# Gate chunk order and on-chip storage of the last four gate chunks between the projection and the branch merge

A Trainium2 kernel in Tile, reviewed for correctness before it was run.

## The reference

~~~python
import math
import jax, jax.numpy as jnp
from jax import lax
import numpy as np
D_MODEL = 2048
BATCH = 1
SEQ = 256
DEPTH = 1
HEAD_DIM = 128
H_A = 4
H_B = 6
H_C = 6
N_HEADS = H_A + H_B + H_C
H_SOFT = H_B + H_C
MIX_WIDTH = N_HEADS * HEAD_DIM
N_BRANCH = 3
D_FF = -(-(8 * D_MODEL) // (3 * 256)) * 256
Q_BLOCK = 128
MOBA_BLOCK = 256
MOBA_TOPK = 3
MOBA_Q_CHUNK = 32
DILATIONS = ((128, 1), (512, 4), (2048, 16))
BAND_BLOCK = 128
N_BUCKETS = 32
MAX_DISTANCE = 2048
RMS_EPS = 1e-6
NEG_INF = -1e30
kernel_name = 'hybrid_sb_moba_dilated_block'
def rmsnorm(x, g):
    xf = x.astype(jnp.float32)
    y = xf * lax.rsqrt(jnp.mean(xf * xf, axis=-1, keepdims=True) + RMS_EPS)
    return (y * g.astype(jnp.float32)).astype(x.dtype)
def t5_bucket(dist):
    max_exact = N_BUCKETS // 2
    d = jnp.maximum(dist, 0)
    df = jnp.maximum(d, 1).astype(jnp.float32)
    large = max_exact + (jnp.log(df / max_exact) / math.log(MAX_DISTANCE / max_exact)
                         * (N_BUCKETS - max_exact)).astype(jnp.int32)
    large = jnp.minimum(large, N_BUCKETS - 1)
    return jnp.where(d < max_exact, d, large)
def stick_breaking_attention(q, k, v):
    B, H, S, hd = q.shape
    scale = hd ** -0.5
    kpos = jnp.arange(S)
    def block(i):
        t0 = i * Q_BLOCK
        qb = lax.dynamic_slice_in_dim(q, t0, Q_BLOCK, axis=2)
        z = jnp.einsum('bhqd,bhkd->bhqk', qb, k).astype(jnp.float32) * scale
        qpos = t0 + jnp.arange(Q_BLOCK)
        past = kpos[None, :] < qpos[:, None]
        log_beta = jax.nn.log_sigmoid(z)
        log_1mb = jnp.where(past, jax.nn.log_sigmoid(-z), 0.0)
        after = lax.cumsum(log_1mb, axis=3, reverse=True) - log_1mb
        w = jnp.where(past, jnp.exp(log_beta + after), 0.0)
        return jnp.einsum('bhqk,bhkd->bhqd', w.astype(v.dtype), v)
    out = lax.map(block, jnp.arange(S // Q_BLOCK))
    return jnp.moveaxis(out, 0, 2).reshape(B, H, S, hd)
def moba_attention(q, k, v, bias_table):
    B, H, S, hd = q.shape
    nb = -(-S // MOBA_BLOCK)
    s_pad = nb * MOBA_BLOCK
    pad = ((0, 0), (0, 0), (0, s_pad - S), (0, 0))
    kp, vp = jnp.pad(k, pad), jnp.pad(v, pad)
    kblk = kp.reshape(B, H, nb, MOBA_BLOCK, hd)
    vblk = vp.reshape(B, H, nb, MOBA_BLOCK, hd)
    scale = hd ** -0.5
    bias_hb = bias_table.T.astype(jnp.float32)
    n_sel = min(MOBA_TOPK, nb - 1)
    own_blk = jnp.arange(S) // MOBA_BLOCK
    if n_sel > 0:
        kmean = jnp.mean(kblk, axis=3)
        gate = jnp.einsum('bhsd,bhnd->bhsn', q, kmean).astype(jnp.float32)
        fully_past = jnp.arange(nb)[None, :] < own_blk[:, None]
        gate = jnp.where(fully_past, gate, NEG_INF)
        _, sel = lax.top_k(gate, n_sel)
        sel_ok = sel < own_blk[:, None]
    b_idx = jnp.arange(B)[:, None, None, None]
    h_idx = jnp.arange(H)[None, :, None, None]
    in_blk = jnp.arange(MOBA_BLOCK)
    def chunk(i):
        t0 = i * MOBA_Q_CHUNK
        qc = lax.dynamic_slice_in_dim(q, t0, MOBA_Q_CHUNK, axis=2)
        tq = t0 + jnp.arange(MOBA_Q_CHUNK)
        b0 = (t0 // MOBA_BLOCK) * MOBA_BLOCK
        k_own = lax.dynamic_slice_in_dim(kp, b0, MOBA_BLOCK, axis=2)
        v_own = lax.dynamic_slice_in_dim(vp, b0, MOBA_BLOCK, axis=2)
        dist = tq[:, None] - (b0 + in_blk)[None, :]
        l_own = jnp.einsum('bhqd,bhkd->bhqk', qc, k_own).astype(jnp.float32) * scale
        l_own = jnp.where(dist >= 0, l_own + bias_hb[:, t5_bucket(dist)], NEG_INF)
        if n_sel == 0:
            p = jax.nn.softmax(l_own, axis=-1).astype(v.dtype)
            return jnp.einsum('bhqk,bhkd->bhqd', p, v_own)
        sc = lax.dynamic_slice_in_dim(sel, t0, MOBA_Q_CHUNK, axis=2)
        ok = lax.dynamic_slice_in_dim(sel_ok, t0, MOBA_Q_CHUNK, axis=2)
        k_sel = kblk[b_idx, h_idx, sc]
        v_sel = vblk[b_idx, h_idx, sc]
        dist_sel = tq[:, None, None] - (sc[..., None] * MOBA_BLOCK + in_blk)
        l_sel = jnp.einsum('bhqd,bhqnkd->bhqnk', qc, k_sel).astype(jnp.float32) * scale
        l_sel = l_sel + bias_hb[h_idx[..., None], t5_bucket(dist_sel)]
        n_past = n_sel * MOBA_BLOCK
        l_sel = jnp.where(ok[..., None], l_sel, NEG_INF).reshape(B, H, MOBA_Q_CHUNK, n_past)
        p = jax.nn.softmax(jnp.concatenate([l_sel, l_own], axis=-1), axis=-1).astype(v.dtype)
        o = jnp.einsum('bhqk,bhqkd->bhqd', p[..., :n_past],
                       v_sel.reshape(B, H, MOBA_Q_CHUNK, n_past, hd))
        return o + jnp.einsum('bhqk,bhkd->bhqd', p[..., n_past:], v_own)
    out = lax.map(chunk, jnp.arange(S // MOBA_Q_CHUNK))
    return jnp.moveaxis(out, 0, 2).reshape(B, H, S, hd)
def dilated_attention(q, k, v, bias_table):
    B, H, S, hd = q.shape
    scale = hd ** -0.5
    bb = BAND_BLOCK
    qi = jnp.arange(bb)[:, None]
    kj = jnp.arange(2 * bb)[None, :]
    delta = qi + bb - kj
    outs, lses = [], []
    for window, r in DILATIONS:
        span = window // r
        L = S // r
        nb = -(-L // bb)
        Lp = nb * bb
        def to_sub(t):
            t = t.reshape(B, H, L, r, hd).swapaxes(2, 3)
            return jnp.pad(t, ((0, 0), (0, 0), (0, 0), (0, Lp - L), (0, 0)))
        def band(t):
            t = jnp.pad(to_sub(t), ((0, 0), (0, 0), (0, 0), (bb, 0), (0, 0))).reshape(B, H, r, nb + 1, bb, hd)
            return jnp.concatenate([t[:, :, :, :-1], t[:, :, :, 1:]], axis=4)
        qs = to_sub(q).reshape(B, H, r, nb, bb, hd)
        kb, vb = band(k), band(v)
        key_idx = (jnp.arange(nb)[:, None, None] - 1) * bb + kj[None]
        mask = (delta >= 0) & (delta <= span) & (key_idx >= 0)
        bias = jnp.transpose(bias_table[t5_bucket(delta * r)], (2, 0, 1)).astype(jnp.float32)
        logits = jnp.einsum('bhrnqd,bhrnkd->bhrnqk', qs, kb).astype(jnp.float32) * scale
        logits = jnp.where(mask, logits + bias[:, None, None], NEG_INF)
        m = jnp.max(logits, axis=-1, keepdims=True)
        p = jnp.exp(logits - m)
        den = jnp.sum(p, axis=-1, keepdims=True)
        o = jnp.einsum('bhrnqk,bhrnkd->bhrnqd', (p / den).astype(v.dtype), vb)
        lse = (m + jnp.log(den))[..., 0]
        def from_sub(t):
            t = t.reshape((B, H, r, Lp) + t.shape[5:])[:, :, :, :L]
            return jnp.swapaxes(t, 2, 3).reshape((B, H, S) + t.shape[4:])
        outs.append(from_sub(o))
        lses.append(from_sub(lse))
    w = jax.nn.softmax(jnp.stack(lses, axis=0), axis=0)
    return jnp.einsum('gbhs,gbhsd->bhsd', w.astype(v.dtype), jnp.stack(outs, axis=0))
def hybrid_layer(x, g_mix, w_in, q_gain, k_gain, w_branch, w_out, g_ffn, w_gu, w_down, rel_bias):
    B, S, _ = x.shape
    h = rmsnorm(x, g_mix)
    proj = h @ w_in
    qkv = proj[..., :3 * MIX_WIDTH].reshape(B, S, 3, N_HEADS, HEAD_DIM)
    qkv = jnp.transpose(qkv, (2, 0, 3, 1, 4))
    q, k, v = qkv[0], qkv[1], qkv[2]
    gates = jax.nn.sigmoid(proj[..., 3 * MIX_WIDTH:].astype(jnp.float32)).astype(x.dtype)
    gates = gates.reshape(B, S, N_BRANCH, D_MODEL)
    o_a = stick_breaking_attention(q[:, :H_A], k[:, :H_A], v[:, :H_A])
    qn = rmsnorm(q[:, H_A:], q_gain[:, None, :])
    kn = rmsnorm(k[:, H_A:], k_gain[:, None, :])
    o_b = moba_attention(qn[:, :H_B], kn[:, :H_B], v[:, H_A:H_A + H_B], rel_bias[:, :H_B])
    o_c = dilated_attention(qn[:, H_B:], kn[:, H_B:], v[:, H_A + H_B:], rel_bias[:, H_B:])
    def flat(o):
        return jnp.transpose(o, (0, 2, 1, 3)).reshape(B, S, -1)
    ea, eb = H_A * HEAD_DIM, (H_A + H_B) * HEAD_DIM
    merged = (gates[:, :, 0] * (flat(o_a) @ w_branch[:ea])
              + gates[:, :, 1] * (flat(o_b) @ w_branch[ea:eb])
              + gates[:, :, 2] * (flat(o_c) @ w_branch[eb:]))
    x = x + merged @ w_out
    h2 = rmsnorm(x, g_ffn)
    gu = h2 @ w_gu
    x = x + (jax.nn.silu(gu[..., :D_FF]) * gu[..., D_FF:]) @ w_down
    return x
def setup_inputs(seed: int = 0) -> dict:
    key = jax.random.key(seed)
    ks = jax.random.split(key, 11)
    def nrm(k, shape, s):
        return jax.random.normal(k, shape, jnp.float32) * s
    return {
        'x': nrm(ks[0], (BATCH, SEQ, D_MODEL), 1.0),
        'g_mix': 1.0 + nrm(ks[1], (DEPTH, D_MODEL), 0.02),
        'w_in': nrm(ks[2], (DEPTH, D_MODEL, 3 * MIX_WIDTH + N_BRANCH * D_MODEL), D_MODEL ** -0.5),
        'q_gain': 1.0 + nrm(ks[3], (DEPTH, H_SOFT, HEAD_DIM), 0.02),
        'k_gain': 1.0 + nrm(ks[4], (DEPTH, H_SOFT, HEAD_DIM), 0.02),
        'w_branch': nrm(ks[5], (DEPTH, MIX_WIDTH, D_MODEL), (MIX_WIDTH / N_BRANCH) ** -0.5),
        'w_out': nrm(ks[6], (DEPTH, D_MODEL, D_MODEL), D_MODEL ** -0.5),
        'g_ffn': 1.0 + nrm(ks[7], (DEPTH, D_MODEL), 0.02),
        'w_gu': nrm(ks[8], (DEPTH, D_MODEL, 2 * D_FF), D_MODEL ** -0.5),
        'w_down': nrm(ks[9], (DEPTH, D_FF, D_MODEL), D_FF ** -0.5),
        'rel_bias': nrm(ks[10], (N_BUCKETS, H_SOFT), 0.5),
    }
def reference(x, g_mix, w_in, q_gain, k_gain, w_branch, w_out, g_ffn, w_gu, w_down, rel_bias):
    for l in range(DEPTH):
        x = hybrid_layer(x, g_mix[l], w_in[l], q_gain[l], k_gain[l], w_branch[l], w_out[l],
                         g_ffn[l], w_gu[l], w_down[l], rel_bias)
    return x
_drawn_inputs = setup_inputs
def setup_inputs(seed=0):
    import zlib
    import numpy as np
    out = dict(_drawn_inputs(seed))
    spreads = {}
    factors = {'g_mix': 5.4, 'q_gain': 8.0, 'k_gain': 8.0, 'g_ffn': 4.011}
    for name, (base, spread) in spreads.items():
        noise = np.random.default_rng([zlib.crc32(name.encode()), seed]).standard_normal(out[name].shape)
        drawn = base * np.exp(spread * noise) if base else spread * noise
        out[name] = __import__('jax').numpy.asarray(drawn.astype(out[name].dtype))
    for name, factor in factors.items():
        out[name] = (out[name] * factor).astype(out[name].dtype)
    return out
~~~

## The kernel before

This version passed the check below.

Parts that the change does not touch are left out, as marked.

~~~python
from contextlib import ExitStack
import numpy as np
import concourse.bass as bass
import concourse.tile as tile
from concourse import mybir
from concourse._compat import with_exitstack
F32 = mybir.dt.float32
F32R = mybir.dt.float32r
U16 = mybir.dt.uint16
AF = mybir.ActivationFunctionType
ALU = mybir.AluOpType
AX = mybir.AxisListType
PSUM = bass.MemoryType.PSUM
DRAM = bass.MemoryType.DRAM
P = 128
D = 2048
S = 256
NT = S // P
KT = D // P
HD = 128
H_A, H_B, H_C = 4, 6, 6
NH = H_A + H_B + H_C
H_SOFT = H_B + H_C
D_FF = 5632
NF = D_FF // P
NB = 512
EPS = 1e-6
SCALE = HD ** -0.5
N_BUCKETS = 32
MAX_DISTANCE = 2048
NEG = -1e30
NDIST = 3 * P
PAR_AT = (0, KT, 2 * KT, 2 * KT + H_SOFT, 2 * KT + 2 * H_SOFT)
NPAR = PAR_AT[-1]
def distance_tables():
# ... lines 36 to 46 left out
    extra = np.concatenate([np.tile(causal, (H_B, 1)), np.tile(dilated, (H_C, 1))])
    return onehot, extra.astype(np.float32)
@with_exitstack
def hybrid_block(ctx: ExitStack, tc: tile.TileContext, x, rel_bias, w_in, w_branch, w_out, w_gu, w_down, xT, gains,
# ... lines 51 to 54 left out
    consts = ctx.enter_context(tc.tile_pool(name="consts", bufs=1))
    small = ctx.enter_context(tc.tile_pool(name="small", bufs=2))
    acc = ctx.enter_context(tc.tile_pool(name="acc", bufs=2, space=PSUM))
    tr = ctx.enter_context(tc.tile_pool(name="tr", bufs=2, space=PSUM))
    pat = ExitStack()
    att = pat.enter_context(tc.tile_pool(name="att", bufs=1, space=PSUM))
    dram = ctx.enter_context(tc.tile_pool(name="dram", bufs=1, space=DRAM))
    consts.tile([P, 344], F32, name="fill")
    par = consts.tile([P, NPAR], F32, name="par")
    nc.scalar.dma_start(par, gains)
    g1, g2, q_gain, k_gain = (par[:, a:b] for a, b in zip(PAR_AT, PAR_AT[1:]))
    ident = consts.tile([P, P], F32, name="ident")
    nc.gpsimd.memset(ident, 0.0)
    tc.keep_in_program_order(nc.gpsimd.affine_select(out=ident, in_=ident, compare_op=ALU.not_equal, fill=1.0, base=0,
                                                     pattern=[[-1, P]], channel_multiplier=1))
    def pool(stack, name, side, bufs=1):
        return stack.enter_context(tc.tile_pool(name=name, bufs=bufs, side=side, reuse_waits="tile"))
    h2_stack, ph1, pm, pgx = ExitStack(), ExitStack(), ExitStack(), ExitStack()
    LINE = 512
    pool(ctx, "rim", "right").tile([P, (LINE - 32) // 4], F32, name="rim")
# ... lines 75 to 77 left out
    def half_kb(dt=F32):
        return scratch.tile([P, NB], dt, name="sc")
    turn = ["ps", "qs"]
    def banks():
        turn.reverse()
        return [acc.tile([P, NB], F32, name=turn[1]) for _ in range(2)]
# ... lines 84 to 89 left out
    def raw_weights(w, row0, c, col0):
        raw = wpool.tile([P, 2, NB], F32, name="w_raw", bufs=4)
# ... lines 92 to 101 left out
    def weights(w, row0, k0, nk, col0):
        for c in range(k0, nk, 2):
            raw = raw_weights(w, row0, c, col0)[0]
            hi = wpool.tile([P, 2, NB], F32R, name="w_hi")
            lo = wpool.tile([P, 2, NB], F32R, name="w_lo")
# ... lines 107 to 144 left out
    def rsqrt_mean(dst, ss, n, cols, engine=nc.vector):
        v = small.tile([P, cols], F32, name=f"rs_v{cols}")
        engine.tensor_scalar(v, ss, 1.0 / n, EPS, op0=ALU.mult, op1=ALU.add)
        y = small.tile([P, cols], F32, name=f"rs_y{cols}")
        nc.scalar.activation(y, v, AF.Ln)
        nc.scalar.activation(y, y, AF.Exp, scale=-0.5)
        t = small.tile([P, cols], F32, name=f"rs_t{cols}")
        for it in range(2):
            engine.tensor_mul(t, y, y)
            engine.tensor_mul(t, t, v)
            engine.tensor_scalar(t, t, -0.5, 1.5, op0=ALU.mult, op1=ALU.add)
            engine.tensor_mul(dst if it else y, y, t)
    def transpose4(src):
        pt = tr.tile([P, 4, P], F32, name="tr")
# ... lines 159 to 161 left out
    class Columns:
        def __init__(self, pl, name, nk):
            self.hi, self.lo = (pl.tile([P, nk, S], F32R, name=f"{name}_{n}") for n in ("hi", "lo"))
# ... lines 165 to 177 left out
    SUM_AT = {3: (1, 0), 5: (1, 1), 6: (0, 0), 7: (0, 1)}
    class Sums:
# ... lines 180 to 184 left out
        def place(self, pl, c):
            self.s[c] = [pl.tile([P, 4, S], F32R, name=f"{self.name}_s{n}{c}") for n in ("hi", "lo")]
        def put_sums(self, c, t0, t1, whole=None):
            sums(t0, t1)
            if whole is not None:
                split(*self.s[c], whole)
            else:
                for t, a in enumerate((t0, t1)):
                    split(*[x[:, :, t * P:(t + 1) * P] for x in self.s[c]], a)
        def form(self, f, c, j):
# ... lines 195 to 198 left out
    class Chunks(Sums):
# ... lines 200 to 205 left out
        def place(self, pl, c):
            if c in self.wc:
                super().place(pl, c)
                self.t[c] = [[pl.tile(sh, F32R, name=f"{self.name}_{t}{n}{c}") for n in ("hi", "lo")]
                             for t, sh in enumerate(([P, 4, P], [P, 2, P]))]
            else:
                self.t[c] = [pl.tile([P, 4, S], F32R, name=f"{self.name}_{n}{c}") for n in ("hi", "lo")]
        def put(self, c, t, src, pin=False):
            if c in self.wc:
                split(*self.t[c][t], src[:, 2:4] if t else src, pin)
            else:
                split(*[x[:, :, t * P:(t + 1) * P] for x in self.t[c]], src, pin)
        def plain(self, t, k):
            c, i = k // 4, k % 4
            if c in self.wc:
                return [x[:, i - 2 if t else i] for x in self.t[c][t]]
            return [x[:, i, t * P:(t + 1) * P] for x in self.t[c]]
    class Both(Sums):
# ... lines 224 to 226 left out
    WC = (0, 1)
    def load(w, k, col0, pl=None, pin=False):
        raw = pl.tile([P, 2, NB], F32, name="g_raw", bufs=6 if pl is gx else 4) if pl else wpool.tile([P, 2, NB], F32, name="w_raw", bufs=4)
        (nc.sync.dma_start if w is w_down and not pin else fetch)(raw, w[k * P:(k + 2) * P, col0:col0 + NB].rearrange("(k p) n -> p k n", p=P))
        return raw
    def parts(src):
        hi = wpool.tile([P, 2, NB], F32R, name="w_hi")
        lo = wpool.tile([P, 2, NB], F32R, name="w_lo")
# ... lines 235 to 242 left out
    def snapshot(ps):
        sb = half_kb()
        nc.scalar.copy(sb, ps)
        return sb
# ... lines 247 to 251 left out
    def begin_pair(acts, w, colA, colB):
        b11, b12 = (quarter(acts, w, 0, col0) for col0 in (colA, colB))
        p11 = [parts(b) for b in b11]
        u = [gx.tile([P, 2, NB], F32, name="u") for _ in acts.wc]
# ... lines 256 to 259 left out
    def project_pair(acts, w, colA, colB, begun=None, nxt=None):
        cols = (colA, colB)
        X, Y = banks()
        Z, V = others()
        def form(ps, f, srcs, start, stop, split=False):
            for i, c in enumerate(acts.wc):
                wh, wl = srcs[i] if split else parts(srcs[i])
                for j in range(2):
                    product(ps, *acts.form(f, c, j), wh[:, j], wl[:, j], start and i + j == 0,
                            stop and i + j == len(acts.wc))
        def rest(n, k, p0, p1, start=False, stop=False, raw=None):
            wh, wl = parts(raw or load(w, k, cols[n]))
            for t, ps in ((1, p1), (0, p0)):
                for j in range(2):
                    product(ps, *acts.plain(t, k + j), wh[:, j], wl[:, j], bool(start and t == 1 and j == 0), stop and j == 1)
        ks = [k for c in range(KT // 4) if c not in acts.wc for k in (4 * c, 4 * c + 2)]
        p11, b12, u, b21, p21 = begun or begin_pair(acts, w, colA, colB)
        form(X, 1, p11, True, True, True)
# ... lines 278 to 293 left out
        nc.vector.tensor_sub(z5, z5, x3)
        c22 = half_kb()
        nc.vector.tensor_add(c22, V, z5)
        form(Z, 3, b22, False, True)
        c12 = half_kb()
        nc.vector.tensor_sub(c12, Z, x2)
        for k in ks[:2]:
# ... lines 301 to 303 left out
        for k in ks[2:]:
            rest(0, k, Y, X, stop=k == ks[-1])
        ahead = begin_pair(*nxt) if nxt else None
        c11 = half_kb()
        nc.vector.tensor_add(c11, Y, s1)
        return (c11, X, c12, c22), ahead
    def idle(n):
        nothing = tr.tile([P, NB], F32, name="tr")
# ... lines 312 to 314 left out
    x1 = dram.tile([NT, P, D], F32, name="x1")
    p1 = pool(ph1, "p1", "left")
    o_raw = p1.tile([P, NH, S], F32, name="o_raw")
# ... lines 318 to 320 left out
    def load_x(c, queue):
        xc = [half_kb() for _ in range(NT)]
        for t in range(NT):
            queue(xc[t], x[t * P:(t + 1) * P, c * NB:(c + 1) * NB])
        return xc
    def squares(xc, dst, c):
        for t in range(NT):
            nc.scalar.activation(half_kb(), xc[t], AF.Square, accum_out=dst[:, t, c:c + 1])
    ss1 = small.tile([P, NT, 4], F32, name="ss1", bufs=1)
    rstd = small.tile([P, NT], F32, name="rstd", bufs=1)
    gq = consts.tile([P, H_SOFT], F32, name="gq")
    V0 = 2 * NH * HD
    G0 = 3 * NH * HD
    ONE_BY_ONE, BOTH = 4, 8
    x_raw = o_raw
    def fetch_x(k, n):
        fetch(x_raw[:, k:k + n, :], xT[:, k:k + n, :])
    def pairs_of_rows(k, col):
        return w_in[k * P:(k + 2) * P, col:col + NB].rearrange("(k p) n -> p k n", p=P)
    RAW = {(k, col): wpool.tile([P, 2, NB], F32, name="w_raw", bufs=4) for k in range(0, ONE_BY_ONE, 2) for col in (V0, G0)}
# ... lines 341 to 362 left out
    with tc.manual_schedule(engines={mybir.EngineType.PE, mybir.EngineType.DVE, mybir.EngineType.Activation}):
        for k in range(ONE_BY_ONE):
            if k % 2 == 0:
                words = {col: [wpool.tile([P, 2, NB], F32R, name=n) for n in ("w_hi", "w_lo")] for col in (V0, G0)}
            if k:
                x_high(k)
            else:
                nc.vector.tensor_scalar(h.hi[:, 0, :], x_raw[:, 0, :], g1[:, :1], None, op0=ALU.mult)
            for col in (V0, G0):
# ... lines 372 to 387 left out
    def first_norm():
# ... lines 389 to 391 left out
        sst = small.tile([P, NT], F32, name="sst", bufs=1)
        nc.vector.tensor_reduce(sst, ss1, op=ALU.add, axis=AX.X)
        rsqrt_mean(rstd, sst, D, NT, nc.gpsimd)
        yield
    rest = [rest_of_x()]
    for k in range(ONE_BY_ONE, BOTH, 2):
# ... lines 398 to 400 left out
        for col in (V0, G0):
            raw = wpool.tile([P, 2, NB], F32, name="w_raw", bufs=4)
            fetch(raw, pairs_of_rows(k, col))
            hi, lo = (wpool.tile([P, 2, NB], F32R, name=n) for n in ("w_hi", "w_lo"))
# ... lines 405 to 427 left out
    def keep_before(blk):
        nc.gpsimd.affine_select(out=blk, in_=blk, compare_op=ALU.is_gt, fill=0.0, base=0,
                                pattern=[[0, 2], [1, P]], channel_multiplier=-1)
    signs = half_kb()
    nc.gpsimd.memset(signs[:, :2 * P], -1.0)
    nc.gpsimd.affine_select(out=signs[:, :P], in_=signs[:, :P], compare_op=ALU.is_gt, fill=0.0, base=0,
                            pattern=[[-1, P]], channel_multiplier=1)
    neg = pa.tile([P, 2 * P], F32R, name="neg", bufs=1)
    nc.scalar.copy(neg, signs[:, :2 * P])
    neg_after, neg_ones = neg[:, :P], neg[:, P:]
    vec = dram.tile([H_SOFT, NDIST], F32, name="vec")
    def parameters():
        tc.keep_in_program_order(nc.vector.tensor_mul(gq, q_gain, k_gain))
        tc.keep_in_program_order(nc.vector.tensor_scalar(gq, gq, SCALE, None, op0=ALU.mult))
        yield
        oh_sb, ex_sb, rb_sb = (half_kb() for _ in range(3))
        oh_r, rb_r = (half_kb(F32R) for _ in range(2))
        nc.gpsimd.dma_start(oh_sb[:N_BUCKETS, :NDIST], onehot)
        nc.gpsimd.dma_start(ex_sb[:H_SOFT, :NDIST], extra)
        nc.gpsimd.dma_start(rb_sb[:N_BUCKETS, :H_SOFT], rel_bias)
        yield
        yield
        pb = tr.tile([P, 4 * P], F32, name="tr")
        nc.gpsimd.tensor_copy(oh_r[:N_BUCKETS, :NDIST], oh_sb[:N_BUCKETS, :NDIST])
        hi, lo = (rb_r[:N_BUCKETS, n:n + H_SOFT] for n in (0, H_SOFT))
        split(hi, lo, rb_sb[:N_BUCKETS, :H_SOFT])
        for part in (hi, lo):
            nc.tensor.matmul(pb[:H_SOFT, :NDIST], part, oh_r[:N_BUCKETS, :NDIST], start=part is hi, stop=part is lo)
        nc.vector.tensor_add(ex_sb[:H_SOFT, :NDIST], ex_sb[:H_SOFT, :NDIST], pb[:H_SOFT, :NDIST])
        nc.gpsimd.dma_start(vec, ex_sb[:H_SOFT, :NDIST])
        yield
    stages.append(parameters())
# ... lines 460 to 465 left out
    def finish(h0, po):
        nc.scalar.copy(o_raw[:, h0:h0 + 2, :], po)
    def stick_breaking(hl, qT, kT, v):
        z = att.tile([P, 2 * NB], F32, name="att")
# ... lines 470 to 475 left out
        l = pa.tile([P, n], F32, name="p", bufs=1)
# ... lines 477 to 479 left out
        sp = pa.tile([P, n], F32, name="pT", bufs=1)
        sp_hi = pa.tile([P, n], F32R, name="sp_hi", bufs=1)
        lo = half_kb(F32R), pa.tile([P, W1], F32R, name="sp_lo", bufs=1)
# ... lines 483 to 493 left out
        c = att.tile([P, 2 * NB], F32, name="att")
        late = c[:, 0:W0].rearrange("p (h q) -> p h q", h=2)[:, :, P:S]
        for i, (early, part) in enumerate(((sp_hi[:, 0:W0], sp_hi[:, W0:n]), lo)):
            nc.tensor.matmul(c[:, 0:W0], neg_after, early, start=not i, stop=False, skip_group_check=True)
            nc.tensor.matmul(late, neg_ones, part.rearrange("p (h q) -> p h q", h=2), start=False, stop=bool(i), skip_group_check=True)
            nc.tensor.matmul(c[:, W0:n], neg_after, part, start=not i, stop=bool(i), skip_group_check=True)
        nc.vector.tensor_add(lb, lb, c[:, :n])
        nc.scalar.activation(lb, lb, AF.Exp)
# ... lines 502 to 505 left out
        po = tr.tile([P, 2, S], F32, name="tr")
# ... lines 507 to 512 left out
    def softmax_pair(h0, hl, qT, kT, v, bias):
        s = att.tile([P, 2 * NB], F32, name="att")
        for i in range(2):
            nc.tensor.matmul(s[:, i * S:(i + 1) * S], qT[:, hl + i, P:S], kT[:, hl + i, :], start=True, stop=True)
        for i in range(2):
            nc.tensor.matmul(s[:, W0 + i * P:W0 + (i + 1) * P], qT[:, hl + i, 0:P], kT[:, hl + i, 0:P],
                             start=True, stop=True)
        n = W0 + W1
        p = pa.tile([P, n], F32, name="p", bufs=1)
        nc.vector.tensor_add(p[:, 0:W0].rearrange("p (h k) -> p h k", h=2),
                             s[:, 0:W0].rearrange("p (h k) -> p h k", h=2), bias)
        nc.vector.tensor_add(p[:, W0:n].rearrange("p (h k) -> p h k", h=2),
                             s[:, W0:n].rearrange("p (h k) -> p h k", h=2), bias[:, :, P:S])
        st = pa.tile([P, 3, 4], F32, name="sm_st")
        nc.vector.tensor_reduce(st[:, 0, 0:2], p[:, 0:W0].rearrange("p (h k) -> p h k", h=2), op=ALU.max,
                                axis=AX.X, negate=True)
        nc.vector.tensor_reduce(st[:, 0, 2:4], p[:, W0:n].rearrange("p (h k) -> p h k", h=2), op=ALU.max,
                                axis=AX.X, negate=True)
        spans = [slice(0, S), slice(S, W0), slice(W0, W0 + P), slice(W0 + P, n)]
        for j, sl in enumerate(spans):
            nc.scalar.activation(p[:, sl], p[:, sl], AF.Exp, bias=st[:, 0, j:j + 1], accum_out=st[:, 1, j:j + 1])
        nc.vector.reciprocal(st[:, 2, :], st[:, 1, :])
        for j, sl in enumerate(spans):
            nc.vector.tensor_scalar(p[:, sl], p[:, sl], st[:, 2, j:j + 1], None, op0=ALU.mult)
        for _ in range(5):
            yield
        pT2 = pa.tile([P, 6 * P], F32, name="pT", bufs=1)
        pTs = [pT2[:, :3 * P], pT2[:, 3 * P:]]
        for i in range(2):
            pt = tr.tile([P, 4 * P], F32, name="tr")
            nc.tensor.transpose(pt[:, 0:P], p[:, W0 + i * P:W0 + (i + 1) * P], ident)
            nc.tensor.transpose(pt[:, P:2 * P], p[:, i * S:i * S + P], ident)
            nc.tensor.transpose(pt[:, 2 * P:3 * P], p[:, i * S + P:(i + 1) * S], ident)
            nc.scalar.copy(pTs[i].rearrange("p (b q) -> p b q", b=3),
                           backwards(pt[:, :3 * P].rearrange("p (b q) -> p b q", b=3)))
            yield
        yield
        po = tr.tile([P, 2, S], F32, name="tr")
        for i in range(2):
            cols = slice((hl + i) * HD, (hl + i + 1) * HD)
            nc.tensor.matmul(po[:, i, :], v[:, 0, cols], pTs[i][:, 0:S], start=True, stop=False)
            nc.tensor.matmul(po[:, i, P:S], v[:, 1, cols], pTs[i][:, S:3 * P], start=False, stop=True)
        finish(h0, po)
    def turn_out(src, room):
        halves = room[:, NB:].bitcast(U16).rearrange("p (b n) -> p b n", b=2)
        tc.keep_in_program_order(nc.scalar.copy(halves, src.bitcast(U16).rearrange("p (n b) -> p b n", b=2)))
        turned = room[:, :NB].bitcast(U16).rearrange("p (k q) -> p k q", k=8)
        tc.keep_in_program_order(nc.scalar.dma_start_transpose(turned, halves.rearrange("p b n -> p (b n)")))
    def turn_in(room):
        words = room[:, NB:]
        turned = room[:, :NB].bitcast(U16).rearrange("p (b k q) -> p b k q", b=2, k=4)
        tc.keep_in_program_order(nc.scalar.copy(words.bitcast(U16).rearrange("p (k q b) -> p b k q", b=2, k=4), turned))
        return words.rearrange("p (k q) -> p k q", k=4)
    joined = []
    def rows_to_columns(g, sbs, dst):
        if g:
            ss = pa.tile([P, 4 * NT * 2], F32, name="ss", bufs=1)
            for i, sb in enumerate(sbs):
                junk = half_kb()
                for hd in range(4):
                    cols = slice(hd * HD, (hd + 1) * HD)
                    nc.scalar.activation(
                        junk[:, cols], sb[:, cols], AF.Square, accum_out=ss[:, 4 * i + hd:4 * i + hd + 1])
                yield
            rr = pa.tile([P, 4 * NT * 2], F32, name="rr", bufs=1)
            rsqrt_mean(rr, ss, HD, 4 * NT * 2)
            yield
        for i, sb in enumerate(sbs):
            if g:
                sb3 = sb.rearrange("p (h d) -> p h d", h=4)
                nc.vector.tensor_mul(sb3, sb3, rr[:, 4 * i:4 * i + 4, None].to_broadcast([P, 4, HD]))
                for _ in range(3):
                    yield
            j, t = divmod(i, NT)
            pt = transpose4(sb)
            d = dst[j][:, :, t * P:(t + 1) * P]
            if j == 0 and g:
                hs = 4 * g - H_A
                nc.vector.tensor_mul(d, backwards(pt), gq[:, hs:hs + 4, None].to_broadcast([P, 4, P]))
            else:
                nc.scalar.copy(d, pt)
            joined.append(j)
        yield
    def until_joined(g):
        while len(joined) < 4 * (g + 1):
            yield
    def attention(g, qT, kT, v):
        biases = []
        if g:
            for hl in (0, 2):
                bias = pa.tile([P, 2, S], F32, name="bias")
                nc.sync.dma_start(bias, bass.AP(tensor=vec.tensor, offset=vec.offset + (4 * g - H_A + hl) * NDIST,
                                                  ap=[[1, P], [NDIST, 2], [1, S]]))
                biases.append(bias)
        for hl in (0, 2):
            if g:
                yield from softmax_pair(4 * g + hl, hl, qT, kT, v, biases[hl // 2])
            else:
                yield from stick_breaking(hl, qT, kT, v)
            yield
    gate_mem = dram.tile([3, 4, NT, P, NB], F32, name="gate_mem")
    def keep_gate(c, b, srcs):
        for t in range(NT):
            gt = half_kb()
            nc.scalar.activation(gt, srcs[t], AF.Sigmoid, scale=rstd[:, t:t + 1])
            nc.gpsimd.dma_start(gate_mem[b, c, t], gt)
    def roots_and_exponents():
        tc.keep_in_program_order(nc.scalar.preload_act_table_set("natural_log_exp_and_others"))
    heads = {}
    def keep_v(g, ps):
        heads["v", g] = v = pa.tile([P, NT, NB], F32, name="v")
        def scaled():
            for t in range(NT):
                nc.scalar.activation(v[:, t, :], ps[t], AF.Copy, scale=rstd[:, t:t + 1])
            yield
        if g:
            finish_stages([scaled()])
        else:
            stages.append(scaled())
    def attend(g):
        slow_stages.append(until_joined(g))
        slow_stages.append(attention(g, *heads["qk", g], heads["v", g]))
        slow_stages.append(mark(g))
    done = []
    def mark(g):
        done.append(g)
        return
        yield
    def finish_heads(g):
        while g not in done:
            advance(slow_stages)
    def keep_qk(g, q0, q1, k0, k1):
        sbs = []
        if not g:
            q_scale = small.tile([P, NT], F32, name="sst", bufs=1)
            nc.vector.tensor_scalar(q_scale, rstd, SCALE, None, op0=ALU.mult)
        for t, (src, own) in enumerate(((q0, True), (q1, False), (k0, True), (k1, True))):
            sb = src if own else half_kb()
            nc.scalar.activation(sb, src, AF.Copy, scale=(rstd if g or t >= NT else q_scale)[:, t % NT:t % NT + 1])
            sbs.append(sb)
        heads["qk", g] = qkT = [pa.tile([P, 4, S], F32, name=f"{n}T") for n in "qk"]
        if g:
            stages.append(rows_to_columns(g, sbs, qkT))
        else:
            slow_stages.append(rows_to_columns(g, sbs, qkT))
            slow_stages.append(attention(g, *qkT, heads["v", g]))
            slow_stages.append(mark(g))
    chunks = [(c, b) for c in range(4) for b in range(3)]
    units = [("v", 0), ("gate", chunks[0]), ("qk", 0), ("qk", 1), ("vv", (1, 2)), ("qk", 2), ("qk", 3),
             ("vg", (3, chunks[1]))]
    units += [("gates", chunks[i:i + 2]) for i in range(2, len(chunks), 2)]
    def gate_col(c, b):
        return 3 * NH * HD + b * D + c * NB
    def pair_of(kind, what):
        if kind == "qk":
            return hs, w_in, what * NB, NH * HD + what * NB
        if kind == "gates":
            return hs, w_in, gate_col(*what[0]), gate_col(*what[1])
        if kind == "vv":
            return hs, w_in, V0 + what[0] * NB, V0 + what[1] * NB
        if kind == "vg":
            return hs, w_in, V0 + what[0] * NB, gate_col(*what[1])
    def in_turn():
        turn.reverse()
        return [acc.tile([P, NB], F32, name=turn[1]) for _ in range(2)]
    def beside():
        return [acc2.tile([P, NB], F32, name=n) for n in "zv"]
    def split_o(k):
        split(o.hi[:, k:k + 4, :], o.lo[:, k:k + 4, :], o_raw[:, k:k + 4, :], True)
    others = in_turn
    ahead = None
    for (kind, what), after in zip(units, units[1:] + [(None, None)]):
        if kind == "gates" and what[0] == chunks[6]:
            finish_stages(slow_stages)
            pat.close()
            acc2 = ctx.enter_context(tc.tile_pool(name="acc2", bufs=1, space=PSUM))
            others = beside
            o = Columns(pool(ph1, "o", "left"), "o", NH)
            for i in range(NH // 4):
                at_split[split_count[0] + 10 * i + 8] = [lambda k=4 * i: split_o(k)]
        nxt = pair_of(*after)
        if kind in ("qk", "gates", "vv", "vg"):
            ps, ahead = project_pair(*pair_of(kind, what), ahead, nxt)
            if others is in_turn:
                turn.reverse()
        else:
            ps = project(h, 0, w_in, 0, KT, V0 + what * NB if kind == "v" else gate_col(*what),
                         *((first_banks[V0 if kind == "v" else G0], BOTH) if what in (0, chunks[0]) else ()))
            ahead = begin_pair(*nxt) if nxt else None
        if kind != "v":
            finish_stages(stages)
        if kind == "v":
            keep_v(what, ps)
        elif kind == "vv":
            finish_heads(0)
            for i, g in enumerate(what):
                keep_v(g, ps[NT * i:NT * (i + 1)])
            attend(1)
        elif kind == "vg":
            finish_heads(1)
            keep_v(what[0], ps[:NT])
            keep_gate(*what[1], ps[NT:])
            roots_and_exponents()
            attend(3)
        elif kind == "qk":
            if what == 3:
                finish_heads(1)
            keep_qk(what, *ps)
            if what == 2:
                attend(2)
        elif kind == "gate":
            keep_gate(*what, ps)
            roots_and_exponents()
        else:
            keep_gate(*what[0], ps[:2])
            keep_gate(*what[1], ps[2:])
    pgx.close()
    tc.keep_in_program_order(nc.scalar.preload_act_table_set("natural_log_exp_and_others"))
    m = Columns(pool(pm, "pm", "right"), "m", KT)
    LAST_H = 2
    def to_m(c, srcs, rooms, out_at, in_at):
        n = split_count[0]
        for t in range(NT):
            behind(n + out_at[t], turn_out, srcs[t], rooms[t])
            behind(n + in_at[t], lambda t: m.put(c, t, turn_in(rooms[t]), True), t)
    def take_gate(gt, src):
        gt.append(half_kb())
        fetch(gt[-1], src)
    turned = pool(ph1, "rooms", "left", NT)
    rooms = [turned.tile([P, 2 * NB], F32, name="room") for _ in range(NT)]
    rooms += [o_raw[:, k:k + 4, :].rearrange("p k q -> p (k q)") for k in range(0, NH, 4)]
    for c in range(4):
        turning = [rooms[(NT * c + t) % len(rooms)] for t in range(NT)]
        ms = [room[:, :NB] for room in turning]
        for b, (k0, nk) in enumerate(((0, H_A), (H_A, H_B), (H_A + H_B, H_C))):
            gt = []
            for t in range(NT):
                behind(split_count[0] + 1 + t, take_gate, gt, gate_mem[b, c, t])
            ps = project(o, k0, w_branch, k0 * P, nk, c * NB)
            for t in range(NT):
                if b == 0:
                    nc.vector.tensor_mul(ms[t], ps[t], gt[t])
                else:
                    nc.vector.tensor_mul(gt[t], ps[t], gt[t])
                    nc.vector.tensor_add(ms[t], ms[t], gt[t])
        to_m(c, ms, turning, *(((4, 7), (10, 12)) if c < 3 else ((4, 5), (6, 6))))
    def out_of_rows(src, rooms, pl, name, bufs):
        rooms.append(pl.tile([P, 2, NB], F32, name=name, bufs=bufs).rearrange("p k n -> p (k n)"))
        turn_out(src, rooms[-1])
    def into_h(c, t, rooms):
        words = turn_in(rooms[t])
        nc.vector.tensor_mul(words, words, g2[:, 4 * c:4 * c + 4, None].to_broadcast([P, 4, P]))
        h2.put(c, t, words)
    def next_h(c, xc):
        n, rooms = split_count[0], []
        out_at, in_at = ((4, 8), (11, 14)) if c < 1 else ((4, 7), (9, 11))
        for t in range(NT):
            behind(n + out_at[t], lambda t: out_of_rows(xc[t], rooms, gx, "g_raw", 6), t)
            behind(n + in_at[t], into_h, c, t, rooms)
        if c in WC:
            behind(n + in_at[1] + 1, lambda: h2.put_sums(c, *[r[:, NB:].rearrange("p (k q) -> p k q", k=4) for r in rooms]))
    def next_h_now(c, xc):
        for t in range(NT):
            pt = transpose4(xc[t])
            hs = half_kb().rearrange("p (k q) -> p k q", k=4)
            nc.vector.tensor_mul(hs, pt, g2[:, 4 * c:4 * c + 4, None].to_broadcast([P, 4, P]))
            h2.put(c, t, hs)
            yield
    ss2 = small.tile([P, NT, 4], F32, name="ss2", bufs=1)
    def keep_x1(c, ps, xc):
        for t in range(NT):
            nc.vector.tensor_add(xc[t], ps[t], xc[t])
            behind(split_count[0] + (6, 9)[t], lambda t: tc.keep_in_program_order(
                nc.scalar.dma_start(x1[t, :, c * NB:(c + 1) * NB], xc[t])), t)
        squares(xc, ss2, c)
        if c < LAST_H:
            next_h(c, xc)
        else:
            stages.append(next_h_now(c, xc))
    for c in range(4):
        xc = [half_kb() for _ in range(NT)]
        for t in range(NT):
            behind(split_count[0] + (1, 2)[t], lambda t: fetch(xc[t], x[t * P:(t + 1) * P, c * NB:(c + 1) * NB]), t)
        ps = project(m, 0, w_out, 0, KT, c * NB)
        if c == 0:
            ph1.close()
            pe = pool(ctx, "pe", "left")
            WD = (4, 6, 8)
            ORDER = [0, 1, 2, 4, 3, 6, 5, 8, 7, 9, 10]
            EARLY = 3
            a = Chunks(None, "a", NF // 4, WD, False)
            for e in ORDER[:EARLY]:
                a.place(pe, e)
            h2 = Chunks(pool(h2_stack, "h2p", "left"), "h", KT // 4, WC)
            gx = pool(h2_stack, "gx2", "left", 2)
        if c == 3:
            ahead = begin_pair(h2, w_gu, 0, D_FF)
        keep_x1(c, ps, xc)
    pm.close()
    pr = pool(ctx, "pr", "right")
    gd = pool(ctx, "gd", "right", 4)
    rstd2 = small.tile([P, NT], F32, name="rstd2", bufs=1)
    def second_norm():
        sst2 = small.tile([P, NT], F32, name="sst2", bufs=1)
        nc.vector.tensor_reduce(sst2, ss2, op=ALU.add, axis=AX.X)
        rsqrt_mean(rstd2, sst2, D, NT)
        for _ in range(8):
            yield
        tc.keep_in_program_order(nc.scalar.preload_act_table_set("silu_and_others"))
        yield
    stages.append(second_norm())
    a_mem = dram.tile([NF // 4, P, 4, S], F32, name="a_mem")
    PAIR = 22
    def into_a(c, t, rooms):
        words = turn_in(rooms[t])
        if c < EARLY:
            behind(split_count[0] + (7, 10)[t], a.put, c, t, words, True)
        else:
            tc.keep_in_program_order(nc.scalar.dma_start(a_mem[c, :, :, t * P:(t + 1) * P], words))
    def to_a(c, srcs, out_at, in_at, room):
        n, rooms = split_count[0], []
        for t in range(NT):
            behind(n + out_at[t], lambda t: out_of_rows(srcs[t], rooms, *room(t)), t)
            behind(n + in_at[t], into_a, c, t, rooms)
    for c in range(D_FF // NB):
        nxt = (h2, w_gu, (c + 1) * NB, D_FF + (c + 1) * NB) if c + 1 < D_FF // NB else None
        (g0, g1_, u0, u1), ahead = project_pair(h2, w_gu, c * NB, D_FF + c * NB, ahead, nxt)
        sg = [half_kb() for _ in range(NT)]
        for t, (g, u) in enumerate(((g0, u0), (g1_, u1))):
            nc.scalar.activation(sg[t], g, AF.Silu, scale=rstd2[:, t:t + 1])
            nc.vector.scalar_tensor_tensor(sg[t], u, rstd2[:, t:t + 1], sg[t], op0=ALU.mult, op1=ALU.mult)
        if c < 9:
            to_a(c, sg, (14, 18), (PAIR + 3, PAIR + 7), lambda t: (pr, "a_raw", 2))
        elif c == 9:
            to_a(c, sg, (6, 10), (14, 18), lambda t: (gd, "g_raw", 4))
        else:
            to_a(c, sg, (5, 9), (14, 18), lambda t: (pd, ("a_hi10", "a_lo10")[t], 1))
    def fetch_a(c):
        raw = pr.tile([P, 2, NB], F32, name="a_raw", bufs=2).rearrange("p k (j q) -> p (k j) q", j=2)
        nc.sync.dma_start(raw, a_mem[c])
        return raw
    def take_a(pl, c, raw):
        a.place(pl, c)
        if c in WD:
# ... lines 857 to 859 left out
            a.put_sums(c, t0, t1, raw)
        else:
            split(*a.t[c], raw, True)
    h2_stack.close()
    pd = pool(ctx, "pd", "left")
    def take_rest():
        cs = ORDER[EARLY:]
        raws = [fetch_a(c) for c in cs[:2]]
        for i, (c, steps) in enumerate(zip(cs, (4, 6, 5, 6, 6, 6, 7, 7))):
            for _ in range(steps):
                yield
# ... lines 871 to 878 left out
    def more_sums(cs, rooms):
        raws = []
        for c in cs:
            raws.append(pr.tile([P, 2, NB], F32, name="a_raw", bufs=2).rearrange("p k (j q) -> p (k j) q", j=2))
            nc.gpsimd.dma_start(raws[-1], a_mem[c])
        yield
        for c, raw, e in zip(cs, raws, rooms):
            a.s[c] = [pe.tile([P, 4, S], F32R, name=f"a_{n}{e}") for n in ("hi", "lo")]
            a.put_sums(c, *(raw[:, :, t * P:(t + 1) * P] for t in range(NT)), raw)
            yield
    def down_pair(c0, mine, spare, queues, more=(), pace=(6, 1)):
# ... lines 890 to 895 left out
        def take_x1():
            for t in range(NT):
                for n in range(2):
                    xc[t, n] = half_kb()
                    nc.sync.dma_start(xc[t, n], x1[t, :, c0 + n * NB:c0 + (n + 1) * NB])
                    yield
        x1_back = take_x1()
        def into(ps, lhs, wh, wl, last=False):
            for j in range(2):
                product(ps, *lhs(j), wh[:, j], wl[:, j], id(ps) not in begun, last and j == 1)
                begun.add(id(ps))
        def rest(c, n, kh, last=False):
# ... lines 908 to 914 left out
        def seven(c, f1, f5, f6, f7, last):
# ... lines 916 to 921 left out
            u = gd.tile([P, 2, NB], F32, name="u", bufs=1)
# ... lines 923 to 940 left out
        def combine(f1, f5, f6, f7):
            s1 = snapshot(f1)
            nc.vector.tensor_add(xc[0, 0], xc[0, 0], s1)
            nc.vector.tensor_add(s1, f6, s1)
            s3 = half_kb()
            nc.vector.tensor_add(s3, f7, s1)
            s5 = snapshot(f5)
# ... lines 948 to 959 left out
        sevens = by_sevens()
        plain = [(c, n, kh) for c in ORDER if c not in by_seven for kh in range(2) for n in range(2)]
        for i, at in enumerate(plain[:-4]):
            rest(*at)
            if i >= 4 * len(more):
                next(with_sums, None)
# ... lines 966 to 985 left out
    def elsewhere():
        return [acc2.tile([P, NB], F32, name=n) for n in "zv"] + [tr.tile([P, NB], F32, name="tr") for _ in range(2)]
    down_pair(0, in_acc, elsewhere, (nc.scalar, nc.gpsimd))
    down_pair(2 * NB, elsewhere, in_acc, (nc.scalar, nc.sync), (5, 7), (3, 2))
_INS = ["x", "rel_bias"]
_WEIGHTS = ["w_in", "w_branch", "w_out", "w_gu", "w_down"]
def kernel(**inputs):
# ... lines 993 to 1005 left out
    for name, a in given.items():
        arrays[f"in_{name}"] = a
        args.append(nc.dram_tensor(f"in_{name}", a.shape, mybir.dt.from_np(a.dtype), kind="ExternalInput").ap())
    args.append(nc.dram_tensor("out_0", (1, S, D), F32, kind="ExternalOutput").ap())
# ... lines 1010 to 1014 left out
~~~

## The change

The gates are computed during the input projection, written to `gate_mem` in DRAM and fetched back when the branch outputs are merged. This version rotates the order of the gate chunks so that the four needed first by the merge are computed last. It leaves those four in `o_raw`, whose attention outputs have been split into `o` by then, which saves their DRAM round trips. The merge takes these gates from `kept` and fetches only the other eight.

~~~diff
--- before.py
+++ after.py
@@ -612,11 +612,12 @@
             yield
     gate_mem = dram.tile([3, 4, NT, P, NB], F32, name="gate_mem")
     def keep_gate(c, b, srcs):
         for t in range(NT):
-            gt = half_kb()
+            gt = kept[c, b][t] if (c, b) in kept else half_kb()
             nc.scalar.activation(gt, srcs[t], AF.Sigmoid, scale=rstd[:, t:t + 1])
-            nc.gpsimd.dma_start(gate_mem[b, c, t], gt)
+            if (c, b) not in kept:
+                nc.gpsimd.dma_start(gate_mem[b, c, t], gt)
     def roots_and_exponents():
         tc.keep_in_program_order(nc.scalar.preload_act_table_set("natural_log_exp_and_others"))
     heads = {}
     def keep_v(g, ps):
@@ -657,8 +658,11 @@
             slow_stages.append(rows_to_columns(g, sbs, qkT))
             slow_stages.append(attention(g, *qkT, heads["v", g]))
             slow_stages.append(mark(g))
     chunks = [(c, b) for c in range(4) for b in range(3)]
+    chunks = chunks[4:] + chunks[:4]
+    kept = {at: [o_raw[:, k:k + 2, :].rearrange("p k q -> p (k q)") for k in (4 * i, 4 * i + 2)]
+            for i, at in enumerate(chunks[8:])}
     units = [("v", 0), ("gate", chunks[0]), ("qk", 0), ("qk", 1), ("vv", (1, 2)), ("qk", 2), ("qk", 3),
              ("vg", (3, chunks[1]))]
     units += [("gates", chunks[i:i + 2]) for i in range(2, len(chunks), 2)]
     def gate_col(c, b):
@@ -744,10 +748,10 @@
     for c in range(4):
         turning = [rooms[(NT * c + t) % len(rooms)] for t in range(NT)]
         ms = [room[:, :NB] for room in turning]
         for b, (k0, nk) in enumerate(((0, H_A), (H_A, H_B), (H_A + H_B, H_C))):
-            gt = []
-            for t in range(NT):
+            gt = list(kept.get((c, b), ()))
+            for t in range(NT if not gt else 0):
                 behind(split_count[0] + 1 + t, take_gate, gt, gate_mem[b, c, t])
             ps = project(o, k0, w_branch, k0 * P, nk, c * NB)
             for t in range(NT):
                 if b == 0:
~~~

## The check

The check is the build for the chip, then a run in the instruction-level simulator with its race detector on. The run must end, and the outputs must be finite and agree with the reference within bounds. The ways it can end:

A. it passes
B. a data race: two accesses to the same memory (SBUF, PSUM or DRAM) that nothing orders, a PSUM bank conflict among them
C. a semaphore race: a wait that different increments can meet, or an increment or clear that is not ordered with a wait and can change what the wait sees
D. deadlock or hang: instructions wait on each other for ever, whether the build finds the cycle, the simulator stops, or the run times out
E. NaN or inf turns up in an output or on the way
F. wrong values: finite, but they differ from the reference by more than the check allows
G. a read of memory that was never written or still holds another tile's data, or an access out of bounds
H. the build refuses the kernel: no space, an operand or instruction that the hardware rules do not allow, or a check of the builder such as low-precision accumulation
I. the chip stops the program with an error

## The review, before the run

**1. `o_raw` reused while attention output is still needed.** `split_o` runs at `split_count[0] + 10 * i + 8`, that is 8, 18, 28 and 38 splits after the `chunks[6]` unit begins. A pair costs 22 splits: 7 products × 2 chunks, plus 4 × 2 plain ones, matching `PAIR = 22`. The first kept write follows the `chunks[8:10]` pair, at about split 44. All four reads of `o_raw` are therefore issued before any kept gate overwrites it, and Tile orders the write after the read. Safe.

**2. Kept gates against `rooms`.**
- The kept places are (0,0) in heads 0–3, (0,1) in 4–7, (0,2) in 8–11 and (1,0) in 12–15. Each `[P, 2, 256]` slice flattens to `[P, 512]`, as `gt` needs.
- Merge chunk `c = 0` uses the two `turned` rooms, so it does not touch `o_raw` as a room.
- `c = 1` uses heads 0–7, whose gates were consumed in `c = 0`. Its own gate, in 12–15, is disjoint.
- `c = 2` uses heads 8–15, after (0,2) and (1,0) are spent.
- The in-place `nc.vector.tensor_mul(gt[t], ps[t], gt[t])` comes after the last need of that gate. Safe.

**3. DRAM reads.** `keep_gate` skips the store and the merge skips `take_gate` under the same key, `kept`. The eight other chunks are both stored and fetched. No unwritten part of `gate_mem` is read.

**4. Slots and deadlock.** `scratch` gets fewer tiles than before, and `behind` gets fewer entries. No new pinned instruction appears, and PSUM bank use is unchanged. `kept` is bound before the unit loop calls `keep_gate`.

**5. The rotation and the early-started gate unit.** This place deserves the least trust. The first gate unit does not start from nothing. During the norm prologue, both `RAW` and the loop `for col in (V0, G0)` multiply the first `BOTH = 8` row tiles of `w_in` into `first_banks`. The loads of row tiles 4 to 7 are `pairs_of_rows(k, col)`, and `G0 = 3 * NH * HD` is 6144. That is the column of gate (0,0).

The unit loop then runs `project(h, 0, w_in, 0, KT, ... gate_col(*what), ...)` and passes `first_banks[... G0], BOTH` whenever `what in (0, chunks[0])`.

Before the change `chunks[0]` was (0,0) and `gate_col(0, 0)` was 6144, so the two agreed. After `chunks = chunks[4:] + chunks[:4]`, `chunks[0]` is (1,1), and `gate_col(1, 1)` is 6144 + 2048 + 512 = 8704. `G0` was not moved with it.

The bank therefore holds row tiles 0–7 against columns 6144–6655, and accumulates row tiles 8–15 against columns 8704–9215 on top. The shapes match and the accumulation group is well formed, so neither the build nor the race detector has cause to object. `keep_gate(1, 1, ps)` stores the sigmoid of this mixture in `gate_mem[1, 1]`, and the merge uses it for branch 1, model columns 512–1023.

Gate (0,0) itself is recomputed fully in the `chunks[8:10]` pair, so only (1,1) is damaged.

**Size of the error.** `g_mix` is scaled by 5.4, so the gate logits have a spread of about 5 and the sigmoids mostly saturate. A logit with half its terms from other columns correlates about 0.5 with the true one, so about a third of these gates land on the wrong side. One gate chunk in twelve is corrupt, and `w_out` spreads it over every output column, roughly a fifth of the mixing term's amplitude. The FFN then carries it on. This is far above the rounding of the hi/lo split products. Everything stays finite, because a sigmoid is bounded.

The V unit still matches: `V0` and `what = 0` are unchanged.

Chances: A 3%, B 1%, C 0.5%, D 1.5%, E 0.5%, F 91%, G 1%, H 1%, I 0.5%.

Forecast: F.

## The result

The version gave wrong values.

~~~text
output 0 (1, 256, 2048): relative error 2.825e-01 (under 2e-2 is asked for); farthest at (0, 154, 675): 3.0974230766296387 for 23.62021827697754
~~~

## The repair

A later version passed the same check. Against the failing version:

~~~diff
--- before.py
+++ after.py
@@ -324,19 +324,19 @@
             queue(xc[t], x[t * P:(t + 1) * P, c * NB:(c + 1) * NB])
         return xc
     def squares(xc, dst, c):
         for t in range(NT):
             nc.scalar.activation(half_kb(), xc[t], AF.Square, accum_out=dst[:, t, c:c + 1])
     ss1 = small.tile([P, NT, 4], F32, name="ss1", bufs=1)
     rstd = small.tile([P, NT], F32, name="rstd", bufs=1)
     gq = consts.tile([P, H_SOFT], F32, name="gq")
     V0 = 2 * NH * HD
-    G0 = 3 * NH * HD
+    G0 = 3 * NH * HD + D + NB
     ONE_BY_ONE, BOTH = 4, 8
     x_raw = o_raw
     def fetch_x(k, n):
         fetch(x_raw[:, k:k + n, :], xT[:, k:k + n, :])
     def pairs_of_rows(k, col):
         return w_in[k * P:(k + 2) * P, col:col + NB].rearrange("(k p) n -> p k n", p=P)
     RAW = {(k, col): wpool.tile([P, 2, NB], F32, name="w_raw", bufs=4) for k in range(0, ONE_BY_ONE, 2) for col in (V0, G0)}
     tc.keep_in_program_order(nc.scalar.preload_act_table_set("natural_log_exp_and_others"))
     for k in range(ONE_BY_ONE):
~~~

## Why

The fault is a start column that was written down twice and moved in only one place. `G0 = 3 * NH * HD` fixes where the prologue reads gate weights. The list `chunks` decides which gate chunk the first gate unit finishes.

The prologue works before the unit loop. `RAW`, the loop `for col in (V0, G0):` and `fetch(raw, pairs_of_rows(k, col))` take row tiles 0 to 7 of `w_in` at columns `V0` and `G0`. The count of eight comes from `ONE_BY_ONE, BOTH = 4, 8`. The lines that fill `first_banks` are left out above. The handover `(first_banks[V0 if kind == "v" else G0], BOTH)` shows that `project` receives those banks and the row tile at which to go on.

With `NH = 16` and `HD = 128`, `G0` is 3 × 16 × 128 = 6144. `gate_col(c, b)` is `3 * NH * HD + b * D + c * NB`.

- Before the change, `chunks[0]` was (0, 0), and `gate_col(0, 0)` is 6144. The two agreed.
- After `chunks = chunks[4:] + chunks[:4]`, `chunks[0]` is (1, 1), and `gate_col(1, 1)` is 6144 + 2048 + 512 = 8704. `G0` is still 6144.

The test `what in (0, chunks[0])` compares the chunk's index pair, not its column. It therefore hands over the old banks. One bank set holds row tiles 0 to 7 times columns 6144 to 6655, with row tiles 8 to 15 times columns 8704 to 9215 added on top. `keep_gate` takes the sigmoid of that sum and stores it as gate (1, 1).

The merge multiplies branch 1 by this gate for model columns 512 to 1023. `w_out` then spreads the error over every output column, and the FFN carries it on. All values stay finite, every wait is met and each shape fits. Only the comparison objects, with a relative error of 2.825e-01 against 2e-2.

Gate (0, 0) is not harmed. It is one of the last four chunks and is computed in full from `gate_col` in a pair unit.

The repair changes one line: `G0 = 3 * NH * HD + D + NB`, which is 8704 and equals `gate_col(1, 1)`. Each use of `G0` printed above goes through the name: `RAW`, `words`, the two column loops and the `first_banks` lookup. All of them move together, so this is a cure and does not merely quiet the check.

It is still a hand-kept constant: another rotation of `chunks` would break it again. Defining `gate_col` and `chunks` ahead of the prologue and setting `G0 = gate_col(*chunks[0])` would tie the two (not run).

The repair leaves the rest of the change as it was: the `kept` views of `o_raw`, the skipped store, and the skipped `take_gate`. The repaired version passes with all of these, so none of them caused the failure.

The evidence does not show the contents of gate (1, 1), nor does it derive the figure 2.825e-01. The farthest point, column 675, lies within 512 to 1023. That proves nothing about the place, since `w_out` mixes all columns.

## On a chip

On a chip this fault should give the same wrong gate, and nothing in the fault itself raises an error, because the code itself asks for products of two different column ranges in one accumulation. This rests on the code and on the Trainium skill, "PSUM — Partial Sum Buffer": a matmul without the first-matmul flag adds wherever the written bit is set. A chip run is not shown.

## The review in hindsight

The review named the cause and the right letter. The deciding step was following the special case `first_banks[... G0], BOTH` back to the prologue and putting numbers on both sides: "`chunks[0]` is (1,1), and `gate_col(1, 1)` is 6144 + 2048 + 512 = 8704. `G0` was not moved with it." The repair sets `G0` to exactly that number.

The earlier points on `o_raw`, `rooms` and the `kept` keys found no fault, and the repaired version, which keeps all that code, passes; the pass does not confirm each count in them.

One weakness is the size estimate, "roughly a fifth of the mixing term's amplitude". It takes the three branches as equally strong without saying so, and no run shows that. The forecast did not hang on it, because any error of that order is well above 2e-2.

## What to carry to other kernels

When a change reorders a work list, look for code that starts the first item early under a constant of its own, and compute both addresses for the new first item. A key such as `chunks[0]` can match while the column behind it does not. Derive the early start from the list itself where possible. Partial sums over different columns accumulate without complaint, so a comparison with the reference may be the only thing that shows the mistake.
